# FFN hidden activations: token-to-feature transposition moved from TensorE to 16-bit DMA transposes, with new staging tiles and deferred steps

A Trainium2 kernel in Tile, reviewed for correctness before it was run.

## The reference

~~~python
import jax, jax.numpy as jnp
from jax import lax
import numpy as np
D_MODEL = 1024
BATCH = 1
SEQ = 256
DEPTH = 2
N_A_LAYERS = DEPTH // 2
N_B_LAYERS = DEPTH - N_A_LAYERS
D_FF = 2816
D_RNN = 1344
N_LRU_BLOCKS = 16
LRU_BLOCK = D_RNN // N_LRU_BLOCKS
CONV_WIDTH = 4
LRU_C = 8.0
N_HEADS = 16
HEAD_DIM = 64
D_ATTN = N_HEADS * HEAD_DIM
Q_BLOCK = 128
EPS = 1e-6
kernel_name = "yoco_rglru_forgetting_attention_macaron"
def rms_norm(x, g):
    xf = x.astype(jnp.float32)
    y = xf * lax.rsqrt(jnp.mean(xf * xf, axis=-1, keepdims=True) + EPS)
    return (y * g.astype(jnp.float32)).astype(x.dtype)
def swiglu(x, w_gate, w_up, w_down):
    return (jax.nn.silu(x @ w_gate) * (x @ w_up)) @ w_down
def causal_depthwise_conv(x, w, b):
    S = x.shape[1]
    xp = jnp.pad(x, ((0, 0), (CONV_WIDTH - 1, 0), (0, 0)))
    y = b
    for k in range(CONV_WIDTH):
        y = y + xp[:, k:k + S] * w[k]
    return y
def rg_lru(x, w_a, b_a, w_x, b_x, lam):
    Bn, S, _ = x.shape
    xb = x.reshape(Bn, S, N_LRU_BLOCKS, LRU_BLOCK)
    r = jax.nn.sigmoid(jnp.einsum('bsnc,ncd->bsnd', xb, w_a).reshape(Bn, S, D_RNN) + b_a)
    i = jax.nn.sigmoid(jnp.einsum('bsnc,ncd->bsnd', xb, w_x).reshape(Bn, S, D_RNN) + b_x)
    log_a = -LRU_C * r.astype(jnp.float32) * jax.nn.softplus(-lam.astype(jnp.float32))
    a = jnp.exp(log_a)
    u = jnp.sqrt(-jnp.expm1(2.0 * log_a)) * (i * x).astype(jnp.float32)
    def combine(c1, c2):
        a1, b1 = c1
        a2, b2 = c2
        return a1 * a2, a2 * b1 + b2
    _, h = lax.associative_scan(combine, (a, u), axis=1)
    return h.astype(x.dtype)
def recurrent_block(x, w_in, conv_w, conv_b, w_a, b_a, w_x, b_x, lam, w_out):
    gx = x @ w_in
    gate, rec = gx[..., :D_RNN], gx[..., D_RNN:]
    rec = causal_depthwise_conv(rec, conv_w, conv_b)
    rec = rg_lru(rec, w_a, b_a, w_x, b_x, lam)
    return (jax.nn.gelu(gate) * rec) @ w_out
def shared_kv(h, g, w_kv, w_f, b_f):
    Bn, S, _ = h.shape
    hn = rms_norm(h, g)
    kv = (hn @ w_kv).reshape(Bn, S, 2, N_HEADS, HEAD_DIM)
    k = kv[:, :, 0].transpose(0, 2, 1, 3)
    v = kv[:, :, 1].transpose(0, 2, 1, 3)
    log_f = jax.nn.log_sigmoid((hn @ w_f + b_f).astype(jnp.float32))
    c = jnp.cumsum(log_f, axis=1).transpose(0, 2, 1)
    return k, v, c
def forgetting_attention(xq, w_q, w_o, k, v, c):
    Bn, S, _ = xq.shape
    q = (xq @ w_q).reshape(Bn, S, N_HEADS, HEAD_DIM).transpose(0, 2, 1, 3) * (HEAD_DIM ** -0.5)
    outs = []
    for blk in range(S // Q_BLOCK):
        q0 = blk * Q_BLOCK
        end = q0 + Q_BLOCK
        logits = jnp.einsum('bhqd,bhkd->bhqk', q[:, :, q0:end], k[:, :, :end]).astype(jnp.float32)
        logits = logits + c[:, :, q0:end, None] - c[:, :, None, :end]
        qpos = q0 + jnp.arange(Q_BLOCK)
        kpos = jnp.arange(end)
        logits = jnp.where(kpos[None, :] <= qpos[:, None], logits, -jnp.inf)
        p = jax.nn.softmax(logits, axis=-1).astype(v.dtype)
        outs.append(jnp.einsum('bhqk,bhkd->bhqd', p, v[:, :, :end]))
    o = jnp.concatenate(outs, axis=2).transpose(0, 2, 1, 3).reshape(Bn, S, D_ATTN)
    return o @ w_o
def setup_inputs(seed: int = 0) -> dict:
    key = jax.random.key(seed)
    ks = iter(jax.random.split(key, 40))
    f32 = jnp.float32
    def nrm(shape, fan_in):
        return jax.random.normal(next(ks), shape, f32) * (fan_in ** -0.5)
    def gain(shape):
        return 1.0 + 0.05 * jax.random.normal(next(ks), shape, f32)
    def small(shape):
        return 0.02 * jax.random.normal(next(ks), shape, f32)
    L, NA, NB = DEPTH, N_A_LAYERS, N_B_LAYERS
    x = jax.random.normal(next(ks), (BATCH, SEQ, D_MODEL), f32)
    u = jax.random.uniform(next(ks), (NA, D_RNN), f32, minval=0.9, maxval=0.999)
    a0 = u ** (1.0 / LRU_C)
    rg_lambda = jnp.log(a0) - jnp.log1p(-a0)
    return {
        "x": x,
        "ffn1_pre_g": gain((L, D_MODEL)),
        "ffn1_w_gate": nrm((L, D_MODEL, D_FF), D_MODEL),
        "ffn1_w_up": nrm((L, D_MODEL, D_FF), D_MODEL),
        "ffn1_w_down": nrm((L, D_FF, D_MODEL), D_FF),
        "ffn1_post_g": gain((L, D_MODEL)),
        "mix_pre_g": gain((L, D_MODEL)),
        "mix_post_g": gain((L, D_MODEL)),
        "ffn2_pre_g": gain((L, D_MODEL)),
        "ffn2_w_gate": nrm((L, D_MODEL, D_FF), D_MODEL),
        "ffn2_w_up": nrm((L, D_MODEL, D_FF), D_MODEL),
        "ffn2_w_down": nrm((L, D_FF, D_MODEL), D_FF),
        "ffn2_post_g": gain((L, D_MODEL)),
        "rg_w_in": nrm((NA, D_MODEL, 2 * D_RNN), D_MODEL),
        "rg_conv_w": nrm((NA, CONV_WIDTH, D_RNN), CONV_WIDTH),
        "rg_conv_b": small((NA, D_RNN)),
        "rg_w_a": nrm((NA, N_LRU_BLOCKS, LRU_BLOCK, LRU_BLOCK), LRU_BLOCK),
        "rg_b_a": small((NA, D_RNN)),
        "rg_w_x": nrm((NA, N_LRU_BLOCKS, LRU_BLOCK, LRU_BLOCK), LRU_BLOCK),
        "rg_b_x": small((NA, D_RNN)),
        "rg_lambda": rg_lambda,
        "rg_w_out": nrm((NA, D_RNN, D_MODEL), D_RNN),
        "kv_norm_g": gain((D_MODEL,)),
        "w_kv": nrm((D_MODEL, 2 * D_ATTN), D_MODEL),
        "w_fgate": nrm((D_MODEL, N_HEADS), D_MODEL),
        "b_fgate": jax.random.uniform(next(ks), (N_HEADS,), f32, minval=1.0, maxval=4.0),
        "attn_w_q": nrm((NB, D_MODEL, D_ATTN), D_MODEL),
        "attn_w_o": nrm((NB, D_ATTN, D_MODEL), D_ATTN),
    }
def reference(x, ffn1_pre_g, ffn1_w_gate, ffn1_w_up, ffn1_w_down, ffn1_post_g,
              mix_pre_g, mix_post_g,
              ffn2_pre_g, ffn2_w_gate, ffn2_w_up, ffn2_w_down, ffn2_post_g,
              rg_w_in, rg_conv_w, rg_conv_b, rg_w_a, rg_b_a, rg_w_x, rg_b_x, rg_lambda, rg_w_out,
              kv_norm_g, w_kv, w_fgate, b_fgate, attn_w_q, attn_w_o):
    h = x
    k = v = c = None
    for layer in range(DEPTH):
        if layer == N_A_LAYERS:
            k, v, c = shared_kv(h, kv_norm_g, w_kv, w_fgate, b_fgate)
        f = swiglu(rms_norm(h, ffn1_pre_g[layer]), ffn1_w_gate[layer], ffn1_w_up[layer], ffn1_w_down[layer])
        h = h + 0.5 * rms_norm(f, ffn1_post_g[layer])
        hn = rms_norm(h, mix_pre_g[layer])
        if layer < N_A_LAYERS:
            j = layer
            m = recurrent_block(hn, rg_w_in[j], rg_conv_w[j], rg_conv_b[j], rg_w_a[j], rg_b_a[j],
                                rg_w_x[j], rg_b_x[j], rg_lambda[j], rg_w_out[j])
        else:
            j = layer - N_A_LAYERS
            m = forgetting_attention(hn, attn_w_q[j], attn_w_o[j], k, v, c)
        h = h + rms_norm(m, mix_post_g[layer])
        f = swiglu(rms_norm(h, ffn2_pre_g[layer]), ffn2_w_gate[layer], ffn2_w_up[layer], ffn2_w_down[layer])
        h = h + 0.5 * rms_norm(f, ffn2_post_g[layer])
    return h
_drawn_inputs = setup_inputs
def setup_inputs(seed=0):
    import zlib
    import numpy as np
    out = dict(_drawn_inputs(seed))
    spreads = {}
    factors = {'rg_b_a': 8.0, 'rg_b_x': 8.0}
    for name, (base, spread) in spreads.items():
        noise = np.random.default_rng([zlib.crc32(name.encode()), seed]).standard_normal(out[name].shape)
        drawn = base * np.exp(spread * noise) if base else spread * noise
        out[name] = __import__('jax').numpy.asarray(drawn.astype(out[name].dtype))
    for name, factor in factors.items():
        out[name] = (out[name] * factor).astype(out[name].dtype)
    return out
~~~

## The kernel before

This version passed the check below.

Parts that the change does not touch are left out, as marked.

~~~python
import math
from contextlib import ExitStack
import concourse.bass as bass
import concourse.tile as tile
from concourse import mybir
from concourse.masks import make_identity
from concourse._compat import with_exitstack
F32 = mybir.dt.float32
F32R = mybir.dt.float32r
BF16 = mybir.dt.bfloat16
AF = mybir.ActivationFunctionType
ALU = mybir.AluOpType
AX = mybir.AxisListType
P = 128
D = 1024
S = 256
DFF = 2816
DRNN = 1344
BLK = 84
RT = 126
NRT = 11
NH = 16
HD = 64
EPS = 1e-6
RAW = 5
WB = 9
HT = 5
LAG = 7
MID = 4
NEG = -1e30
LOAD = 1.9
LATE = 4.0
SHARE = 0.8
def width(i):
    return RT if i < 10 else BLK
@with_exitstack
def trunk_kernel(ctx: ExitStack, tc: tile.TileContext, A: dict, out: bass.AP):
    nc = tc.nc
    ctx.enter_context(nc.allow_non_contiguous_dma(reason="small blocks of the gate weights"))
    ctx.enter_context(tc.manual_schedule(engines={mybir.EngineType.PE}))
    cpool = ctx.enter_context(tc.tile_pool(name="const", bufs=1))
    wpool = ctx.enter_context(tc.tile_pool(name="w", bufs=1))
    hpool = ctx.enter_context(tc.tile_pool(name="h", bufs=1))
    spool = ctx.enter_context(tc.tile_pool(name="small", bufs=4))
    psum = ctx.enter_context(tc.tile_pool(name="psum", bufs=1, space=bass.MemoryType.PSUM))
    dram = ctx.enter_context(tc.tile_pool(name="dram", bufs=1, space=bass.MemoryType.DRAM))
    uid = [0]
    def nm(s):
        uid[0] += 1
        return f"{s}_{uid[0]}"
    def mmbank():
        return psum.tile([P, 512], F32, tag="mm", name=nm("mm"), bufs=4)
    def gtbank():
        return psum.tile([P, 512], F32, tag="gt", name=nm("gt"), bufs=2)
    def trbank():
        return psum.tile([P, 512], F32, tag="tr", name=nm("tr"), bufs=2)
    pace = {"t": 7.0}
    def tensor_work(n):
        pace["t"] += n * 0.445e-3
    pend = []
    queue = []
    purse = [0.0]
    def defer(n, fn):
        pend.append([n, fn])
    def tick():
        for p in list(pend):
            p[0] -= 1
            if p[0] < 0:
                pend.remove(p)
                p[1]()
        purse[0] = min(purse[0] + SHARE, SHARE)
        if state["p"] >= OPEN:
# ... lines 73 to 82 left out
    h = [hpool.tile([P, D], F32, tag=f"h{t}", name=f"h{t}") for t in range(2)]
    def load_h(t, a, b, q=nc.sync):
        q.dma_start(h[t][:, a * P:b * P], A["x"][0, t * P:(t + 1) * P, a * P:b * P])
    grow0 = spool.tile([P, 512], F32, tag="junk", name="grow0", bufs=1)[:16, :P]
    nc.scalar.dma_start(grow0, A["ffn1_pre_g"].rearrange("l (k p) -> (l k) p", p=P))
    ident = cpool.tile([P, P], F32, name="ident")
    make_identity(nc, ident)
    identr = cpool.tile([P, P], F32R, name="identr")
    nc.vector.tensor_copy(identr, ident)
    mhalf = cpool.tile([P, 1], F32, name="mhalf")
    nc.gpsimd.memset(mhalf, -0.5)
    warm = cpool.tile([P, 1], F32, name="warm")
    nc.scalar.activation(warm, mhalf, AF.Silu)
    def keep_busy(n):
        ps = trbank()
        for _ in range(n):
            nc.tensor.matmul(ps, nc.const_aps.tensor(1.0, (P, P), BF16), nc.const_aps.tensor(1.0, (P, 512), BF16),
                             start=True, stop=True)
    gT = cpool.tile([P, 56], F32, name="gT")
    def gains_T(rows, n, c):
        tp = trbank()
        nc.tensor.transpose(tp[:, :n], rows, ident[:n, :n])
        nc.vector.tensor_scalar(gT[:, c:c + n], tp[:, :n], 32.0, None, ALU.mult)
    GI = {("ffn1", 0): 0, ("ffn1", 1): 8, ("mix", 0): 16, ("mix", 1): 24,
          ("ffn2", 0): 32, ("ffn2", 1): 40, "kv": 48}
    xhi = hpool.tile([P, 8, S], F32R, name="xhi")
    xlo = hpool.tile([P, 8, S], F32R, name="xlo")
# ... lines 110 to 115 left out
    def new_raw():
        return wpool.tile([P, 1024], F32, tag="raw", name=nm("raw"), bufs=RAW)
    def load_raw(src, parts, n, pieces=1):
        v = new_raw()[:parts, :n]
        if len(src.shape) == 3:
            a, m = src.shape[1] // pieces, n // pieces
            for c in range(pieces):
                nc.sync.dma_start(v[:, c * m:(c + 1) * m].rearrange("p (a b) -> p a b", a=a),
                                  src[:, c * a:(c + 1) * a, :])
        else:
            nc.sync.dma_start(v, src)
        return v
    def split(rawv, parts, n, pieces=1, pin=False):
        u = Unit()
        hi = wpool.tile([P, 1024], F32R, tag="whi", name=nm("whi"), bufs=WB)
        lo = wpool.tile([P, 1024], F32R, tag="wlo", name=nm("wlo"), bufs=WB)
        m = n // pieces
        for c in range(0, n, m):
            up = nc.scalar.activation(hi[:parts, c:c + m], rawv[:, c:c + m], AF.Copy)
            if settled[0] or pin:
                tc.keep_in_program_order(up)
                settled[0] = False
            nc.vector.tensor_tensor(lo[:parts, c:c + m], rawv[:, c:c + m], hi[:parts, c:c + m].bitcast(F32), ALU.subtract)
        u.hi, u.lo = hi[:parts, :n], lo[:parts, :n]
        return u
    def mm3(ps, xh, xl, wh, wl, first, last):
        tensor_work(3 * wh.shape[1])
        nc.tensor.matmul(ps, xh, wh, start=first, stop=False)
        nc.tensor.matmul(ps, xh, wl, start=False, stop=False)
        nc.tensor.matmul(ps, xl, wh, start=False, stop=last)
    def mm3w(ps, wh, wl, xh, xl, first, last):
        tensor_work(3 * xh.shape[1])
        nc.tensor.matmul(ps, wh, xh, start=first, stop=False)
        nc.tensor.matmul(ps, wh, xl, start=False, stop=False)
        nc.tensor.matmul(ps, wl, xh, start=False, stop=last)
    def rstd_of(ss, n, f=1.0, add=nc.gpsimd):
        v = spool.tile([P, 1], F32, tag="nv", name=nm("nv"))
        add.tensor_scalar(v, ss[:, 0:1], ss[:, 1:2] if n == 2 else 0.0, D * EPS * f * f, ALU.add, ALU.add)
        r = spool.tile([P, 1], F32, tag="rstd", name=nm("rstd"), bufs=8)
        nc.gpsimd.tensor_tensor(r, v, mhalf, ALU.pow)
        return r
    def square_sum(src, acc, f=1.0):
        junk = spool.tile([P, D], BF16, tag="junk", name=nm("junk"), bufs=1)
        nc.scalar.activation(junk[:, :src.shape[1]], src, AF.Square, scale=f, accum_out=acc)
    def new_ss():
        return spool.tile([P, 2], F32, tag="ss", name=nm("ss"))
    def to_tp(src, n):
        tp = gtbank()
        for j in range(4):
            nc.tensor.transpose(tp[:, j * P:(j + 1) * P], src[:, n * 512 + j * P:n * 512 + (j + 1) * P], ident)
        return tp
    def x_upper(tp, dest, n):
        gi, xh, xl = dest
        xg = hpool.tile([P, 4, P], F32, tag="t1", name=nm("xg"), bufs=2)
        g = gT[:, gi + 4 * n:gi + 4 * n + 4].unsqueeze(2).to_broadcast([P, 4, P])
        nc.vector.tensor_tensor(xg, tp.rearrange("p (a b) -> p a b", a=4), g, ALU.mult)
        nc.scalar.activation(xh[:, 4 * n:4 * n + 4, :], xg, AF.Copy)
        return xg
    def x_lower(xg, dest, n):
        gi, xh, xl = dest
        nc.vector.tensor_tensor(xl[:, 4 * n:4 * n + 4, :], xg, xh[:, 4 * n:4 * n + 4, :].bitcast(F32), ALU.subtract)
    def to_x(tps, dest):
        with tc.high_priority():
# ... lines 179 to 181 left out
    def to_x_tiles(tps, dest):
# ... lines 183 to 185 left out
        with tc.high_priority():
            for k in range(8):
                src, g = operands(k)
                nc.scalar.activation(xh[:, k, :], src, AF.Copy, scale=g)
            for k in range(8):
                src, g = operands(k)
                nc.vector.scalar_tensor_tensor(xl[:, k, :], src, g, xh[:, k, :].bitcast(F32), ALU.mult, ALU.subtract)
    rs = [None, None]
    settled = [False]
# ... lines 195 to 198 left out
    def enter(t, dests, pf, gb, half, last=False, normed=False, wait=3):
        f = 1.0 / 16 if half else 1.0 / 32
        ss = new_ss()
        t1 = []
        urgent = tc.high_priority()
        urgent.__enter__()
        for n in range(2):
            square_sum(pf[n], ss[:, n:n + 1], f)
        for n in range(2):
            if n == 1 and last:
                r = rstd_of(ss, 2, f, nc.vector)
            t1.append(hpool.tile([P, 512], F32, tag="t1", name=nm("t1"), bufs=2))
            nc.vector.tensor_tensor(t1[n], pf[n], gb[:, n * 512:(n + 1) * 512], ALU.mult)
        if not last:
            r = rstd_of(ss, 2, f)
        sp, aq = nc.sync, nc.scalar
        pieces = [(n * 512, 512, None) for n in range(2)]
        if last:
            pieces = ([(0, 1024, sp)] if t == 0 else
                      [(0, 256, sp), (256, 256, aq), (512, 256, sp), (768, 256, aq)])
        for c, m, q in pieces:
            hn = h[t][:, c:c + m]
            for a in range(c, c + m, 512):
                n = min(m, 512)
                nc.vector.scalar_tensor_tensor(h[t][:, a:a + n], t1[a // 512][:, a % 512:a % 512 + n], r[:, 0:1],
                                               h[t][:, a:a + n], ALU.mult, ALU.add)
            if last:
# ... lines 226 to 237 left out
        def normed_x():
# ... lines 239 to 243 left out
            for n in range(2):
                hn.append(hpool.tile([P, 512], F32, tag="t1", name=nm("hn"), bufs=2))
                nc.vector.tensor_scalar(hn[n], h[t][:, n * 512:(n + 1) * 512], rs[t][:, 0:1], None, ALU.mult)
            def go():
                tps = []
                for n in range(2):
                    tp = gtbank()
                    for j in range(4):
                        nc.tensor.transpose(tp[:, j * P:(j + 1) * P], hn[n][:, j * P:(j + 1) * P], ident)
                    tps.append(tp)
                to_x_tiles(tps, dests[0])
            defer(6, go)
        if normed:
            norm()
            settled[0] = True
        else:
            defer(wait, inputs)
    def gain_bcast(src):
        gb = hpool.tile([P, D], F32, tag="gb", name=nm("gb"), bufs=1)
        nc.sync.dma_start(gb, src.partition_broadcast(P))
        return gb
    items = []
# ... lines 266 to 268 left out
    OPEN = 4
# ... lines 270 to 274 left out
    def prepare_next(must=False):
        i = state["p"]
        if i >= len(items) or i >= WB and done.get(i - WB, 0) < 2:
            assert not must, i
            return
        if n_q[0] + 3 < i < n_q[0] + 8 and state["a"] < i - near and not must:
            return
        if i not in landed:
            landed[i] = max(landed.get(i - 1, 4.0) + LOAD, pace["t"] if i < RAW else split_at[i - RAW] + LATE)
        if landed[i] > pace["t"] and not must:
            return
# ... lines 286 to 290 left out
    def slot(t, i):
        while state["p"] <= i:
            prepare_next(True)
        items[i][1](t, units[i])
        done[i] = done.get(i, 0) + (1 if t is not None else 2)
        if done[i] == 2:
            units.pop(i)
        tick()
    def run(n, lag_in=LAG, lag_out=LAG):
        s = state["a"]
        while state["b"] < n:
# ... lines 302 to 305 left out
            if a < n and a - b < lag:
                slot(0, a)
                state["a"] += 1
            else:
                slot(1, b)
                state["b"] += 1
    def proj_items(w, c0, nn, get_x, post, nk=8):
        kper = min(1024 // nn, 4)
        acc = {}
        for k0 in range(0, nk, kper):
            kn = min(kper, nk - k0)
            def fetch(k0=k0, kn=kn, pieces=1):
                return load_raw(w[k0 * P:(k0 + kn) * P, c0:c0 + nn].rearrange("(k p) n -> p k n", p=P), P, kn * nn, pieces)
            def prep(fetch=fetch, kn=kn):
                return split(fetch(), P, kn * nn)
# ... lines 321 to 333 left out
            if len(items) < OPEN:
                first_loads.append(fetch)
            items.append((prep, work))
    def pair_items(wa, wb, c0, nn, get_x, post):
        acc = {}
        for k0 in range(0, 8, 2):
            def prep(k0=k0):
                raw = new_raw()
                v = raw.rearrange("p (k s n) -> p k s n", k=2, s=2)
                for s, w in enumerate((wa, wb)):
                    nc.sync.dma_start(v[:, :, s, :], w[k0 * P:(k0 + 2) * P, c0:c0 + nn].rearrange("(k p) n -> p k n", p=P))
                return split(raw, P, 1024)
            def work(t, u, k0=k0):
# ... lines 347 to 351 left out
                if k0 == 6:
                    post(t, acc[t][:, :nn], acc[t][:, nn:2 * nn])
            items.append((prep, work))
    def row_items(w, widths, get_x, post, rows=2, rows0=2, late=False):
        acc = {}
        kept = [[], []]
        nk = len(widths)
        r0 = 0
        for k, kp in enumerate(widths):
            def prep(kp=kp, r0=r0, k=k):
                return split(load_raw(w[r0:r0 + kp, :], kp, D), kp, D, pin=late and k > 3)
            def work(t, u, k=k):
                if k == 0:
                    acc[t] = [mmbank(), mmbank()]
                m = rows if t == 1 else rows0
                if k >= nk - m:
                    kept[t].append((k, u))
                    if k < nk - 1:
                        return
                    todo = [(kk, uu, n) for n in range(2) for (kk, uu) in kept[t]]
                else:
                    todo = [(k, u, n) for n in range(2)]
                for (kk, uu, n) in todo:
                    mm3(acc[t][n], *get_x(t, kk), uu.hi[:, n * 512:(n + 1) * 512], uu.lo[:, n * 512:(n + 1) * 512],
                        kk == 0, kk == nk - 1)
                if k == nk - 1:
                    post(t, acc[t])
            items.append((prep, work))
            r0 += kp
    def ahead(i, fn):
        prep, work = items[i]
        def both():
            fn()
            return prep()
        items[i] = (both, work)
    def ffn_items(pool_of, wg, wu, wd, post_g, next_dests, last=False, normed=False):
        hid = {}
        sil = {}
        box = {}
        def hid_tiles(t):
            if t not in hid:
                hid[t] = (pool_of().tile([P, 22, P], F32R, tag=f"hhi{t}", name=nm("hhi"), bufs=1),
                          pool_of().tile([P, 22, P], F32R, tag=f"hlo{t}", name=nm("hlo"), bufs=1))
            return hid[t]
        def post_gate(c0, nn):
            def f(t, ps):
                s = pool_of().tile([P, 512], F32, tag="sil", name=nm("sil"), bufs=2)
                nc.scalar.activation(s[:, :nn], ps, AF.Silu, scale=rs[t][:, 0:1])
                sil[t] = s
            return f
        def post_up(c0, nn):
            alone = nn < 512
            made = []
            def f(t, ps):
                hh, hl = hid_tiles(t)
                s = sil[t][:, :nn]
                pr = pool_of().tile([P, 512], F32, tag="prod", name=nm("prod"), bufs=2)
                nc.vector.scalar_tensor_tensor(pr[:, :nn], ps, rs[t][:, 0:1], s, ALU.mult, ALU.mult)
                if alone:
                    moved = pool_of().tile([P, 512], F32R, tag="sil", name=nm("prr"), bufs=2)
                else:
                    moved = hpool.tile([P, 512], F32R, tag="t1", name=nm("prr"), bufs=2)
                nc.sync.dma_start(moved[:, :nn].bitcast(F32), pr[:, :nn])
                made.append((moved, hh, hl))
                if alone or t == 1:
                    todo = list(made)
                    made.clear()
                    defer(HT, lambda: [hidden_T(*m) for m in todo])
            def hidden_T(moved, hh, hl):
                tp = trbank()
                for j in range(nn // P):
                    nc.tensor.transpose(tp[:, j * P:(j + 1) * P].bitcast(F32R), moved[:, j * P:(j + 1) * P], identr)
                k0 = c0 // P
                hv = hh[:, k0:k0 + nn // P, :].rearrange("p a b -> p (a b)")
                lv = hl[:, k0:k0 + nn // P, :].rearrange("p a b -> p (a b)")
                nc.scalar.activation(hv, tp[:, :nn], AF.Copy)
                nc.vector.tensor_tensor(lv, tp[:, :nn], hv.bitcast(F32), ALU.subtract)
            return f
        i0 = len(items)
        for i in range(5):
            proj_items(wg, i * 512, 512, main_x, post_gate(i * 512, 512))
            proj_items(wu, i * 512, 512, main_x, post_up(i * 512, 512))
        last_up = post_up(2560, 256)
        def post_both(t, pg, pu):
            post_gate(2560, 256)(t, pg)
            last_up(t, pu)
        pair_items(wg, wu, 2560, 256, main_x, post_both)
        def load_gb():
            box["gb"] = gain_bcast(post_g)
        ahead(i0 + 24, load_gb)
        def post_down(t, accs):
            enter(t, next_dests(t), accs, box["gb"], True, last, normed)
        row_items(wd, [P] * 22, lambda t, k: (hid[t][0][:, k, :], hid[t][1][:, k, :]), post_down, 4 if last else 2)
        return i0
    def std_dests(gi):
        return lambda t: [main_dest(gi, t)]
    pools = {}
    def open_pool(key, name):
        cm = tc.tile_pool(name=name, bufs=1, reuse_waits="tile")
        pools[key] = cm.__enter__()
        return cm
    def other_gains():
        grow = spool.tile([P, 512], F32, tag="junk", name="grow", bufs=1)[:40, :P]
        for i, name in enumerate(("mix_pre_g", "ffn2_pre_g")):
            nc.gpsimd.dma_start(grow[16 * i:16 * i + 16, :], A[name].rearrange("l (k p) -> (l k) p", p=P))
        nc.gpsimd.dma_start(grow[32:40, :], A["kv_norm_g"].rearrange("(k p) -> k p", p=P))
        defer(5, lambda: gains_T(grow, 40, 16))
    def log1p_into(dst, e, pool, shape, tag):
        d = pool.tile(shape, F32, name=nm(tag))
        s = pool.tile(shape, F32, name=nm(tag))
        q = pool.tile(shape, F32, name=nm(tag))
        w = pool.tile(shape, F32, name=nm(tag))
        nc.vector.tensor_scalar(d, e, 2.0, None, ALU.add)
        nc.vector.reciprocal(d, d)
        nc.vector.tensor_tensor(s, e, d, ALU.mult)
        nc.vector.tensor_tensor(q, s, s, ALU.mult)
        nc.vector.tensor_scalar(w, q, 1.0 / 17.0, None, ALU.mult)
        for c in (15, 13, 11, 9, 7, 5, 3):
            nc.vector.scalar_tensor_tensor(w, w, 1.0 / c, q, ALU.add, ALU.mult)
        nc.vector.scalar_tensor_tensor(w, w, 1.0, s, ALU.add, ALU.mult)
        nc.vector.tensor_scalar(dst, w, 2.0, None, ALU.mult)
    rw_cm = tc.tile_pool(name="rgw", bufs=1)
    rw = rw_cm.__enter__()
    NP = 8 * NRT
    prow = rw.tile([NP, RT], F32, name="prow")
    par = rw.tile([RT, NP], F32, name="par")
    hb = rw.tile([RT, 2 * NRT], F32, name="hb")
    la = rw.tile([RT, NRT], F32, name="la")
    ex = rw.tile([RT, NRT], F32, name="ex")
    sp = rw.tile([RT, NRT], F32, name="sp")
    sp2 = rw.tile([RT, NRT], F32, name="sp2")
    sp4 = rw.tile([RT, NRT], F32, name="sp4")
    def rg_params_load():
        nc.gpsimd.memset(prow, 0.0)
        rows = [A["rg_conv_w"][0, i] for i in range(4)] + [A[n][0] for n in ("rg_conv_b", "rg_b_a", "rg_b_x", "rg_lambda")]
        for i, r in enumerate(rows):
            nc.gpsimd.dma_start(prow[i * NRT:i * NRT + 10, :], r[:10 * RT].rearrange("(t p) -> t p", p=RT))
            nc.gpsimd.dma_start(prow[i * NRT + 10:i * NRT + 11, :BLK], r[10 * RT:].rearrange("(t p) -> t p", p=BLK))
    def rg_params():
        tp = trbank()
        nc.tensor.transpose(tp[:RT, :NP], prow, ident[:NP, :NP])
        nc.vector.tensor_copy(par, tp[:RT, :NP])
        nc.vector.tensor_scalar(hb, par[:, 5 * NRT:7 * NRT], 0.5, None, ALU.mult)
        lam = par[:, 7 * NRT:8 * NRT]
        nc.scalar.activation(la, lam, AF.Abs)
        nc.scalar.activation(ex, la, AF.Exp, scale=-1.0)
        def rest():
# ... lines 499 to 502 left out
            nc.vector.tensor_scalar(sp4, sp, -4.0, None, ALU.mult)
        defer(1, rest)
    gw = {}
    fcm = open_pool("f", "ffn_a")
    ffn_items(lambda: pools["f"], A["ffn1_w_gate"][0], A["ffn1_w_up"][0], A["ffn1_w_down"][0], A["ffn1_post_g"][0],
              std_dests(GI[("mix", 0)]), normed=True)
    n_ffn1 = len(items)
    GCOLS = [(0, 512), (512, 512), (1024, DRNN - 1024)]
    rg = {}
    def w_in(c0, n, k0, kn):
        return A["rg_w_in"][0, k0 * P:(k0 + kn) * P, c0:c0 + n].rearrange("(k p) n -> p k n", p=P)
    gacc = {}
    toks = {}
    plain = []
    xcs, tt, th, yy = {}, {}, {}, {}
    def add_gate_unit(g, k0, kn):
        c0, nn = GCOLS[g]
        def prep():
            return split(load_raw(w_in(c0, nn, k0, kn), P, kn * nn), P, kn * nn)
        def work(t, u):
            if k0 == 0:
# ... lines 524 to 528 left out
            if k0 + kn == 8:
                if t not in toks:
                    toks[t] = pools["r"].tile([P, DRNN], F32, name=f"tok{t}")
                tok = toks[t][:, c0:c0 + nn]
                if (g, t) == (0, 0):
                    nc.scalar.activation(tok, ps, AF.Gelu_apprx_tanh)
                else:
                    nc.scalar.activation(tok, ps, AF.Copy)
                    plain.append(tok)
        rg[f"g{sum(n[0] == 'g' and n[1] != 'w' for n in rg)}"] = len(items)
        items.append((prep, work))
    def tiles_of(p):
        return [2 * p, 2 * p + 1] if p < 5 else [10]
    def pw(p):
        return RT if p < 5 else BLK
    def add_rec_units(p):
        tl = tiles_of(p)
        n = sum(width(i) for i in tl)
        c0 = DRNN + tl[0] * RT
        ks = [(0, 4), (4, 4)] if p < 5 else [(0, 8)]
        got = []
        for (k0, kn) in ks:
            def prep(k0=k0, kn=kn):
                return split(load_raw(w_in(c0, n, k0, kn), P, kn * n), P, kn * n)
            def work(t, u, k0=k0, kn=kn):
                got.append(u)
                if k0 + kn < 8:
                    return
                ps = mmbank()
                for j, i in enumerate(tl):
                    w = width(i)
                    for k in range(8):
                        uu, kk = got[k // kn], k % kn
                        o = kk * n + j * RT
                        mm3w(ps[:w, j * S:(j + 1) * S], uu.hi[:, o:o + w], uu.lo[:, o:o + w], xhi[:, k, :], xlo[:, k, :],
                             k == 0, k == 7)
                        if k == 3 or k == 7 and j == 0:
                            tick()
                conv(p, ps)
            rg[f"r{p}{'ab'[k0 // 4]}"] = len(items)
            items.append((prep, work))
    def conv(p, ps):
        tl, w = tiles_of(p), pw(p)
        if p >= 4:
            flush(("y", (p - 4) // 2))
        xc = pools["r"].tile([RT, 2, S], F32, tag="xc", name=nm("xc"), bufs=4)
# ... lines 575 to 578 left out
        def taps(j, i):
            for k in (2, 1, 0):
                s = 3 - k
                nc.vector.scalar_tensor_tensor(xc[:w, j, s:], ps[:w, j * S:(j + 1) * S - s],
                                               par[:w, k * NRT + i:k * NRT + i + 1], xc[:w, j, s:], ALU.mult, ALU.add)
        first = [(1.25, ("c", p), lambda j=j, i=i: taps(j, i)) for j, i in enumerate(tl)]
        n = max([i for i, q in enumerate(queue) if q[1][0] == "c"], default=-1)
        queue[n + 1:n + 1] = first
    def gw_unit(p):
        tl, w = tiles_of(p), pw(p)
        m = len(tl)
        n = m * RT if m == 2 else BLK
        box = {}
        def prep():
            v = box["w"] = rw.tile([P, 1024], F32, tag="gy", name=nm("gw"), bufs=6)[:w, :2 * m * n]
            nc.gpsimd.memset(v, 0.0)
            for g, name in enumerate(("rg_w_a", "rg_w_x")):
                src = A[name][0]
                o = g * m * n
                if m == 1:
                    nc.sync.dma_start(v[:, o:o + BLK], src[15])
                    continue
                nc.sync.dma_start(v[0:84, o:o + 84], src[3 * p])
                nc.sync.dma_start(v[84:126, o + 84:o + 168], src[3 * p + 1, 0:42, :])
                nc.sync.dma_start(v[0:42, o + n + 84:o + n + 168], src[3 * p + 1, 42:84, :])
                nc.sync.dma_start(v[42:126, o + n + 168:o + n + 252], src[3 * p + 2])
        def work():
            wv, xc = box["w"], xcs[p]
# ... lines 607 to 610 left out
            def gate(g, j, k, rows, start, stop):
                o = g * m * n + k * n + j * RT
                nc.tensor.matmul(ps[j][:w, g * S:(g + 1) * S], wv[rows, o:o + w], xc[rows, k, :], start=start, stop=stop,
                                 skip_group_check=True)
            for g in range(2):
                for j in range(m):
                    gate(g, j, j, slice(0, w), g == 0, m == 1)
            tick()
            if m == 2:
                for g in range(2):
                    gate(g, 0, 1, slice(0, 64), False, True)
                    gate(g, 1, 0, slice(64, w), False, True)
            th[p] = [pools["r"].tile([RT, 2, S], F32, tag=f"th{g}", name=nm("th"), bufs=3) for g in range(2)]
            for g in range(2):
# ... lines 625 to 631 left out
    def after_gates(p):
# ... lines 633 to 636 left out
        def zz():
            if p % 2 == 0:
                tt[p // 2] = pools["r"].tile([RT, 4, S], F32, tag="tt", name=nm("tt"), bufs=3)
# ... lines 640 to 647 left out
        def newton2():
            nc.vector.scalar_tensor_tensor(b, b, 2.0, z, ALU.subtract, ALU.mult)
            nc.vector.tensor_scalar(z, b, -2.0, -1.0, ALU.mult, ALU.add)
        s = m / 2
# ... lines 652 to 654 left out
    def batch(g):
# ... lines 656 to 673 left out
        def gate_T(t):
            tok = toks[t][:, 4 * g * RT:]
            tp = tps[t] = trbank()
            for j in range(len(pairs) * 2 if g < 2 else 3):
                w = width(4 * g + j)
                nc.tensor.transpose(tp[:w, j * P:(j + 1) * P], tok[:, j * RT:j * RT + w], ident)
        def product(t):
            y = ys[t] = pools["r"].tile([RT, 4, P], F32, tag="y", name=nm("y"), bufs=2)
            if t == 0:
                yy[g] = [rw.tile([P, 1024], F32R, tag="gy", name=nm("y"), bufs=6).rearrange("p (t a b) -> p t a b", t=2, a=4)
                         for _ in range(2)]
            for (a, b, w) in parts_of(g):
                tp = tps[t][:w, a * P:b * P].rearrange("p (a b) -> p a b", a=b - a)
                nc.vector.tensor_tensor(y[:w, a:b, :], tp, tt[g][:w, a:b, t * P:(t + 1) * P], ALU.mult)
                nc.scalar.activation(yy[g][0][:w, t, a:b, :], y[:w, a:b, :], AF.Copy)
        def low(t):
            yh, yl = yy[g]
            for (a, b, w) in parts_of(g):
                nc.vector.tensor_tensor(yl[:w, t, a:b, :], ys[t][:w, a:b, :], yh[:w, t, a:b, :].bitcast(F32), ALU.subtract)
        key = ("y", g)
        q = [(0.0, key, roots)]
        for p in pairs:
            s = len(tiles_of(p)) / 2
            q.append((1.3 * s, key, lambda p=p: u_of(p)))
            q += [(0.72, key, lambda p=p, j=j: scan(p, j)) for j in range(len(tiles_of(p)))]
        q.append((0.0, key, lambda: (gate_T(0), gate_T(1))))
        for t in range(2):
            q.append((0.7, key, lambda t=t: product(t)))
        for t in range(2):
            q.append((0.7, key, lambda t=t: low(t)))
        queue.extend(q)
    def parts_of(g):
        return [(0, 4, RT)] if g < 2 else [(0, 2, RT), (2, 3, BLK)]
    for g in range(2):
        for k0 in range(0, 8, 2):
# ... lines 709 to 718 left out
    RG_ORDER = ("0g0 0g1 0g2 0g3 0g4 0g5 0g6 0g7 1g0 1g1 r0 1g2 r1 gw0 1g3 1g4 r2 gw1 1g5 1g6 r3 gw2 1g7 "
                "0g8 0g9 0g10 r4 gw3 r5 1g8 gw4 1g9 1g10 gw5").split()
    OUT_ORDER = [0] * 8 + [1] * 6 + [0] * 3 + [1] * 5
# ... lines 722 to 730 left out
    row_items(A["rg_w_out"][0], [width(i) for i in range(NRT)], get_yy,
              lambda t, accs: enter(t, [main_dest(GI[("ffn2", 0)], t)], accs, gbox["mix0"], False))
    ahead(n_rg, load_gb("mix0", A["mix_post_g"][0]))
    n_wout = len(items)
    kv = {}
    zx = [None, None]
    def dests_l1(t):
        if t == 0:
            for i, s in enumerate(("hhi0", "hlo0")):
                z = pools["f"].tile([P, 22, P], F32R, tag=s, name=nm("z" + s[1:3]), bufs=1)
                zx[i] = z[:, :16, :].rearrange("p (k t) b -> p k t b", t=2)
        return [main_dest(GI[("ffn1", 1)], t), (GI["kv"], zx[0][:, :, t, :], zx[1][:, :, t, :])]
    ffn_items(lambda: pools["f"], A["ffn2_w_gate"][0], A["ffn2_w_up"][0], A["ffn2_w_down"][0], A["ffn2_post_g"][0], dests_l1)
    n_ffn2 = len(items)
    def kv_tiles():
        lp = ctx.enter_context(tc.tile_pool(name="kv", bufs=1, reuse_waits="tile"))
        kv["kT"] = lp.tile([P, NH // 2, S], F32, name="kT")
        kv["v"] = [lp.tile([P, D], F32, name=f"v{t}") for t in range(2)]
        kv["lf"] = [lp.tile([P, NH + 8], F32, name=f"lf{t}")[:, :NH] for t in range(2)]
        kv["cq"] = [lp.tile([P, NH], F32, name=f"cq{t}") for t in range(2)]
        kv["bfb"] = lp.tile([P, NH], F32, name="bfb")
        kv["triu"] = lp.tile([P, P], F32, name="triu")
        kv["one"] = lp.tile([P, 32], F32, name="one")[:, :1]
        kv["bias0"] = lp.tile([P, NH, P], F32, name="bias0")
        kv["rows"] = dram.tile([NH, S], F32, name="crows")
        kv["roots"] = dram.tile([1, S], F32, name="roots")
        kv["bias1"] = dram.tile([P, NH, S], F32, name="bias1d")
    def kv_constants():
        keep = tc.keep_in_program_order
        triu = kv["triu"]
        keep(nc.gpsimd.dma_start(kv["bfb"], A["b_fgate"].partition_broadcast(P)))
        keep(nc.gpsimd.memset(triu, 1.0))
        keep(nc.gpsimd.affine_select(out=triu, in_=triu, compare_op=ALU.is_ge, fill=0.0, base=0,
                                     pattern=[[1, P]], channel_multiplier=-1))
        keep(nc.gpsimd.memset(kv["one"], 1.0))
    def only_earlier(v):
        tc.keep_in_program_order(
            nc.gpsimd.affine_select(out=v, in_=v, compare_op=ALU.is_ge, fill=NEG, base=0,
                                    pattern=[[0, 4], [-1, P]], channel_multiplier=1))
    def key_rows(v, h0, nh, k):
        tc.keep_in_program_order(nc.gpsimd.dma_start(v, kv["rows"][h0:h0 + nh, k * P:(k + 1) * P].partition_broadcast(P)))
    parts_of_bias = {}
    def bias_rows(i):
        def f():
            if i == 0:
                key_rows(kv["bias1"][:, :, :P], 0, NH, 0)
            v = parts_of_bias[i] = pools["f"].tile([P, 512], F32, tag="sil", name=nm("bp"), bufs=2).rearrange(
# ... lines 778 to 789 left out
    def heads_T(ps, t, n, scale, dst):
        tok = pools["a"].tile([P, 512], F32, tag="pT", name=nm("htok"), bufs=4)
# ... lines 792 to 800 left out
    def root_rows():
# ... lines 802 to 804 left out
        kv["rb"] = pools["f"].tile([P, 512], F32, tag="prod", name="rb", bufs=2)[:, :S]
# ... lines 806 to 834 left out
    def post_f(t, ps):
        fp = pools["f"]
        z = fp.tile([P, NH], F32, tag="z", name=nm("z"), bufs=2)
        az = fp.tile([P, NH], F32, tag="az", name=nm("az"), bufs=2)
        lp = fp.tile([P, NH], F32, tag="lp", name=nm("lp"), bufs=2)
# ... lines 840 to 849 left out
    def running(t):
# ... lines 851 to 858 left out
        ct = pools["f"].tile([NH, P], F32, name=f"c{t}")
# ... lines 860 to 869 left out
    VCOLS = [(0, 344), (344, 340), (684, 340)]
    def v_items(c0, n, extra):
        nn = n + extra
        acc = {}
# ... lines 874 to 909 left out
    def att_tiles():
        ap = pools["a"]
        att["q"] = [ap.tile([P, NH // 2, P], F32, name=f"qT{t}") for t in range(2)]
        att["bias1"] = ap.tile([P, NH, S], F32, name="bias1")
        att["oh"] = [ap.tile([P, 8, P], F32R, name=f"oh{t}") for t in range(2)]
        att["ol"] = [ap.tile([P, 8, P], F32R, name=f"ol{t}") for t in range(2)]
    def attention(t):
# ... lines 917 to 922 left out
        G = NH // per
        def logits(hg):
# ... lines 925 to 935 left out
            if h0 % 8 == 0:
                box["sm"] = spool.tile([P, 8], F32, tag="sm", name=nm("sm"))
            for g in (hg, hg + 1):
                hds = range(g * per, (g + 1) * per)
                mx = spool.tile([P, 8], F32, tag="mx", name=nm("mx"))
                pe = ap.tile([P, per, w], F32, tag="pe", name=nm("pe"), bufs=3)
# ... lines 942 to 956 left out
        def turn(hg):
# ... lines 958 to 961 left out
            pT = box["pT", hg] = ap.tile([P, 4, P], F32, tag="pT", name=nm("pT"), bufs=4)
# ... lines 963 to 986 left out
    row_items(A["attn_w_o"][0], [P] * 8, lambda t, k: (att["oh"][t][:, k, :], att["ol"][t][:, k, :]),
              lambda t, accs: enter(t, [main_dest(GI[("ffn2", 1)], t)], accs, gbox["mix1"], False, wait=4),
              rows0=1, late=True)
    ahead(n_q[0] + 2, load_gb("mix1", A["mix_post_g"][1]))
# ... lines 991 to 993 left out
    ATT_ORDER = ("0 0 0 0 0 0 0 l0 0 1 n0 l0 1 1 t0 n0 1 l0 v0 1 t0 n0 l0 1 v0 n0 1 t0 l1 1 v0 t0 n1 l1 0 v0 "
# ... lines 995 to 1001 left out
    raws = [new_raw() for _ in range(OPEN)]
    def load_w(i, a, b, q=nc.sync):
        q.dma_start(raws[i][:, a * 512:b * 512].rearrange("p (k n) -> p k n", k=b - a),
                          A["ffn1_w_gate"][0, (2 * i + a) * P:(2 * i + b) * P, :512].rearrange("(k p) n -> p k n", p=P))
# ... lines 1006 to 1018 left out
    parts = [[wpool.tile([P, 1024], F32R, tag=s, name=nm(s), bufs=WB) for s in ("whi", "wlo")] for _ in range(OPEN)]
# ... lines 1020 to 1173 left out
_INS = ['x', 'ffn1_pre_g', 'ffn1_w_gate', 'ffn1_w_up', 'ffn1_w_down', 'ffn1_post_g', 'mix_pre_g', 'mix_post_g',
# ... lines 1175 to 1177 left out
_OUTS = [((1, 256, 1024), 'float32')]
def kernel(**inputs):
# ... lines 1180 to 1186 left out
    for name in _INS:
        a = _np.ascontiguousarray(inputs[name])
        arrays[f"in_{name}_dram"] = a
        args[name] = nc.dram_tensor(f"in_{name}_dram", a.shape, _mybir.dt.from_np(a.dtype), kind="ExternalInput").ap()
    outs = []
    for i, (shape, dtype) in enumerate(_OUTS):
        dt = _mybir.dt.from_np(_np.dtype(dtype))
        outs.append(nc.dram_tensor(f"out_{i}_dram", shape, dt, kind="ExternalOutput").ap())
# ... lines 1195 to 1200 left out
~~~

## The change

The product of the gate and up projections has to be turned from token-major to feature-major before the down projection. The change takes this off TensorE and PSUM: each fp32 product is split by GpSimd into planes of low and high 16-bit halves, and one crossbar DMA transpose turns all its 128-column blocks. A second GpSimd copy interleaves the halves back into fp32 inside the low-part tile, from which ScalarE and VectorE make the hi/lo float32r pair. Each token tile is handled on its own, and the steps are spread over later slots with `defer` so that no engine waits for the DMA.

~~~diff
--- before.py
+++ after.py
@@ -7,8 +7,9 @@
 from concourse._compat import with_exitstack
 F32 = mybir.dt.float32
 F32R = mybir.dt.float32r
 BF16 = mybir.dt.bfloat16
+U16 = mybir.dt.uint16
 AF = mybir.ActivationFunctionType
 ALU = mybir.AluOpType
 AX = mybir.AxisListType
 P = 128
@@ -23,9 +24,8 @@
 HD = 64
 EPS = 1e-6
 RAW = 5
 WB = 9
-HT = 5
 LAG = 7
 MID = 4
 NEG = -1e30
 LOAD = 1.9
@@ -399,34 +399,33 @@
                 nc.scalar.activation(s[:, :nn], ps, AF.Silu, scale=rs[t][:, 0:1])
                 sil[t] = s
             return f
         def post_up(c0, nn):
-            alone = nn < 512
-            made = []
             def f(t, ps):
                 hh, hl = hid_tiles(t)
                 s = sil[t][:, :nn]
                 pr = pool_of().tile([P, 512], F32, tag="prod", name=nm("prod"), bufs=2)
                 nc.vector.scalar_tensor_tensor(pr[:, :nn], ps, rs[t][:, 0:1], s, ALU.mult, ALU.mult)
-                if alone:
-                    moved = pool_of().tile([P, 512], F32R, tag="sil", name=nm("prr"), bufs=2)
-                else:
-                    moved = hpool.tile([P, 512], F32R, tag="t1", name=nm("prr"), bufs=2)
-                nc.sync.dma_start(moved[:, :nn].bitcast(F32), pr[:, :nn])
-                made.append((moved, hh, hl))
-                if alone or t == 1:
-                    todo = list(made)
-                    made.clear()
-                    defer(HT, lambda: [hidden_T(*m) for m in todo])
-            def hidden_T(moved, hh, hl):
-                tp = trbank()
-                for j in range(nn // P):
-                    nc.tensor.transpose(tp[:, j * P:(j + 1) * P].bitcast(F32R), moved[:, j * P:(j + 1) * P], identr)
-                k0 = c0 // P
-                hv = hh[:, k0:k0 + nn // P, :].rearrange("p a b -> p (a b)")
-                lv = hl[:, k0:k0 + nn // P, :].rearrange("p a b -> p (a b)")
-                nc.scalar.activation(hv, tp[:, :nn], AF.Copy)
-                nc.vector.tensor_tensor(lv, tp[:, :nn], hv.bitcast(F32), ALU.subtract)
+                halves = hpool.tile([P, 512], F32, tag="t1", name=nm("pl"), bufs=2).bitcast(U16)[:, :2 * nn]
+                nc.gpsimd.tensor_copy(halves.rearrange("p (h f) -> p h f", h=2),
+                                      pr[:, :nn].bitcast(U16).rearrange("p (f h) -> p h f", h=2))
+                defer(1, lambda: hidden_T(halves, hh, hl))
+            def hidden_T(halves, hh, hl):
+                m, k0 = nn // P, c0 // P
+                turned = hpool.tile([P, 512], F32, tag="t1", name=nm("pt"), bufs=2).bitcast(U16)[:, :2 * nn]
+                turned = turned.rearrange("p (a b) -> p a b", b=P)
+                nc.sync.dma_start(turned, halves, transpose=True)
+                hv = hh[:, k0:k0 + m, :].rearrange("p a b -> p (a b)")
+                lv = hl[:, k0:k0 + m, :].rearrange("p a b -> p (a b)")
+                def join():
+                    nc.gpsimd.tensor_copy(lv.bitcast(U16).rearrange("p (f h) -> p h f", h=2),
+                                          turned.rearrange("p (h a) b -> p h (a b)", h=2))
+                def parts():
+                    x = lv.bitcast(F32)
+                    nc.scalar.activation(hv, x, AF.Copy)
+                    nc.vector.tensor_tensor(lv, x, hv.bitcast(F32), ALU.subtract)
+                defer(3, join)
+                defer(6, parts)
             return f
         i0 = len(items)
         for i in range(5):
             proj_items(wg, i * 512, 512, main_x, post_gate(i * 512, 512))
~~~

## The check

The check is the build for the chip, then a run in the instruction-level simulator with its race detector on. The run must end, and the outputs must be finite and agree with the reference within bounds. The ways it can end:

A. it passes
B. a data race: two accesses to the same memory (SBUF, PSUM or DRAM) that nothing orders, a PSUM bank conflict among them
C. a semaphore race: a wait that different increments can meet, or an increment or clear that is not ordered with a wait and can change what the wait sees
D. deadlock or hang: instructions wait on each other for ever, whether the build finds the cycle, the simulator stops, or the run times out
E. NaN or inf turns up in an output or on the way
F. wrong values: finite, but they differ from the reference by more than the check allows
G. a read of memory that was never written or still holds another tile's data, or an access out of bounds
H. the build refuses the kernel: no space, an operand or instruction that the hardware rules do not allow, or a check of the builder such as low-precision accumulation
I. the chip stops the program with an error

## The review, before the run

**Slots of tag `t1` (highest risk).** `hpool` tag `t1` has `bufs=2`. Each product now takes two tiles from it: `halves` in `post_up`, and `turned` in `hidden_T`. `halves` is released only when `nc.sync.dma_start(turned, halves, transpose=True)` has read it, and that DMA is the first write of `turned`. So each product must hold both slots at once. The first writes must come as H, T, H, T. If they come as H, H, T, both slots hold `halves` tiles, neither can be released, and the build finds a cycle.

`halves` is written inside the slot's work, while `turned` waits for `defer(1, ...)`. `tick()` runs after the work. At the post's own tick the counter goes 1→0, and at the next slot's tick it goes 0→−1 and fires. The next slot's work is therefore traced before `turned`. Two posts in adjacent slots give H, H, T.

**When posts are adjacent.** An FFN has 8 units for each of five 512-wide chunks, then 4 pair units. Posts fall at units 7, 15, 23, 31, 39 and 43. `run` alternates `slot(1, b)`, `slot(0, b + lag)`.
- Lag 7: post (1,39) falls between slots (0,45) and (0,46). Post (1,8i+7) comes three slots before (0,8i+15). The order H, T, H, T holds, and the earlier `join` can run ahead of the waiting transpose.
- Lag 4: `slot(0,42)`, `slot(1,39)`, `slot(0,43)`. Post (1,39) and post (0,43) are adjacent, so token 1's `halves` and token 0's `halves` fill both slots before token 1's `turned`.

`LAG = 7` and `MID = 4` stand together, and `run` takes `lag_in` and `lag_out`. A middle lag of 4 fits, although the lines that choose it are not shown. Units 39–43 of 66 lie in the middle of a run. The old code sent the 256-wide chunk through tag `sil` (`if alone:`), which kept its staging tile out of `t1`; the new code drops that.

**Transpose legality.** The DMA is on SP (HWDGE), has a 2-byte dtype, 128 source partitions and an SBUF destination. This meets the constraints in the Trainium skill's "DMA: Bandwidth & Descriptors". The 3-D destination `[128, 2m, 128]` relies on the builder accepting blocked output; this is not shown elsewhere in the visible code. All transposes use one queue.

**Layout.** With `turned[q, h*m+j, b] = halves[b, (h*m+j)*128+q]`, `join` puts half h of `pr[b, j*128+q]` at u16 index `(j*128+b)*2+h`. That is the right feature-major fp32 word. At nn=256 the shapes give 4 blocks, also consistent.

**float32r producer.** `join` writes `lv.bitcast(U16)` into a tile that feeds float32r matmuls. VectorE rewrites all of it as F32R before any matmul reads it. A check that looks at every writer of the tile could object; one that looks at the last writer would not.

**Numerics.** The GpSimd u16 copies stay exact even through fp32, since 65535 < 2^24. The in-place subtract reads and writes the same address per element. The rounding of hi and lo is as before.

**Ordering of hidden tiles.** A post at tick T gives the transpose at T+1, `join` at T+5 and `parts` at T+8. Rows 20 and 21 are first read at unit 65, 22 own slots later. No unwritten read.

**`prod`, `sil`, PSUM.** `pr` is released by the GpSimd copy, with no dependence on TensorE. `trbank` use falls. The accumulation flags are unchanged.

**Races.** Every access goes through Tile tiles and views, so the bitcast views are ordered.

Least trust: `halves` and `turned` sharing the two `t1` slots with `defer(1, ...)` between them.

A 0.28, B 0.02, C 0.01, D 0.47, E 0.01, F 0.04, G 0.02, H 0.14, I 0.01

Forecast: D

## The result

The version deadlocked.

~~~text
DeadlockException: Deadlock detected!
Tile gb_441_2413 (needed by I-2414, InstDMACopy from kernel.py::263) is waiting for a slot of tag 'gb' of pool 'h' (bufs=1); all of that tag's slots are held by gb_123_647.
Tile pt_247_1251 (needed by I-1252, InstDmaTransposeAnt from kernel.py::416) is waiting for a slot of tag 't1' of pool 'h' (bufs=2); all of that tag's slots are held by pl_240_1229, pl_246_1247.
Tile raw_344_1749 (needed by I-1750, InstDMACopy from kernel.py::123) is waiting for a slot of tag 'raw' of pool 'w' (bufs=5); all of that tag's slots are held by raw_327_1663, raw_330_1675, raw_333_1687, raw_336_1699, raw_339_1711.
If the tiles on a line above must be live at the same time, raise bufs= for their tag or give some of them another tag.
  line 1194, in kernel: with _tile.TileContext(nc) as tc:
~~~

## The repair

A later version passed the same check. Against the failing version:

~~~diff
--- before.py
+++ after.py
@@ -400,33 +400,32 @@
                 sil[t] = s
             return f
         def post_up(c0, nn):
             def f(t, ps):
                 hh, hl = hid_tiles(t)
                 s = sil[t][:, :nn]
                 pr = pool_of().tile([P, 512], F32, tag="prod", name=nm("prod"), bufs=2)
                 nc.vector.scalar_tensor_tensor(pr[:, :nn], ps, rs[t][:, 0:1], s, ALU.mult, ALU.mult)
                 halves = hpool.tile([P, 512], F32, tag="t1", name=nm("pl"), bufs=2).bitcast(U16)[:, :2 * nn]
+                turned = pr.bitcast(U16)[:, :2 * nn].rearrange("p (a b) -> p a b", b=P)
                 nc.gpsimd.tensor_copy(halves.rearrange("p (h f) -> p h f", h=2),
                                       pr[:, :nn].bitcast(U16).rearrange("p (f h) -> p h f", h=2))
-                defer(1, lambda: hidden_T(halves, hh, hl))
-            def hidden_T(halves, hh, hl):
+                defer(1, lambda: hidden_T(halves, turned, hh, hl))
+            def hidden_T(halves, turned, hh, hl):
                 m, k0 = nn // P, c0 // P
-                turned = hpool.tile([P, 512], F32, tag="t1", name=nm("pt"), bufs=2).bitcast(U16)[:, :2 * nn]
-                turned = turned.rearrange("p (a b) -> p a b", b=P)
                 nc.sync.dma_start(turned, halves, transpose=True)
                 hv = hh[:, k0:k0 + m, :].rearrange("p a b -> p (a b)")
                 lv = hl[:, k0:k0 + m, :].rearrange("p a b -> p (a b)")
                 def join():
-                    nc.gpsimd.tensor_copy(lv.bitcast(U16).rearrange("p (f h) -> p h f", h=2),
+                    nc.gpsimd.tensor_copy(halves.rearrange("p (f h) -> p h f", h=2),
                                           turned.rearrange("p (h a) b -> p h (a b)", h=2))
                 def parts():
-                    x = lv.bitcast(F32)
+                    x = halves.bitcast(F32)
                     nc.scalar.activation(hv, x, AF.Copy)
                     nc.vector.tensor_tensor(lv, x, hv.bitcast(F32), ALU.subtract)
                 defer(3, join)
                 defer(6, parts)
             return f
         i0 = len(items)
         for i in range(5):
             proj_items(wg, i * 512, 512, main_x, post_gate(i * 512, 512))
             proj_items(wu, i * 512, 512, main_x, post_up(i * 512, 512))
~~~

## Which parts matter

Each of these was run through the same check:

- only the part of the repair at lines 409 to 415 (from `nc.gpsimd.tensor_copy(halves.rearrange("p (h f) -> p h f", h=2),`) of the failing version: was refused by the build ("DOES NOT COMPILE: [INTERNAL_ERROR] [NCC_INLA001] Unhandled exception with message: === BIR verification failed === / Reason: Instruction output is consumed by FP32r matmult I-1261 but is not rounded to FP32r / Instruction: I-409")
- only the part of the repair at lines 420 to 423 (from `nc.gpsimd.tensor_copy(lv.bitcast(U16).rearrange("p (f h) -> p h f", h=`) of the failing version: deadlocked, as before

## Why

**The fault.** Each product takes two tiles of tag `t1`, which has `bufs=2`. The first is `halves`, allocated and written by GpSimd inside the slot's work in `post_up`. The second is `turned`, allocated in `hidden_T`, which runs later through `defer(1, lambda: hidden_T(halves, hh, hl))`. The only reader of `halves` is `nc.sync.dma_start(turned, halves, transpose=True)`, and that instruction is also the first write of `turned`. So `halves` can be released only after a second `t1` slot has been obtained.

`defer(1, ...)` survives one `tick()`. At the post's own tick the counter goes from 1 to 0, and at the next slot's tick it goes to −1 and fires. The next slot's work is therefore traced before `turned`. If that work is another post, the order in the tag is halves, halves, turned.

**How the message follows.** In code order the tiles are `pl_240_1229`, then `pl_246_1247`, then `pt_247_1251`. Had `pl_240`'s transpose been traced before `pl_246`, its `pt` tile would have had to be first written before `pl_246` was. That same write would have let `pl_240` go. Since `pl_240` still holds its slot, `pt_247` is its transpose output. The number next after 246 also agrees with the deferred call firing in the tick that follows the second post.

- `pt_247` waits for a slot held by the two earlier tiles.
- `pl_240` waits for the DMA that writes `pt_247`.
- `pl_246` waits for its own transpose, whose output comes later still in the tag.

No release is possible.

**The other two lines of the message.** `gb_123` was traced long before `gb_441`. A `gb` tile is read in `enter`, after the down projection, which needs the hidden tiles that the stuck transpose feeds. That explains its line if it is this FFN's gain. The `raw` line has five earlier holders; the message does not say what blocks their splits. The repair changes neither tag and passes, so both lines are consequences.

**The repair.** Lines 409 to 415 remove the deadlock. `turned` becomes a view of `pr`, whose `prod` slot is already held, so the transpose needs no new slot and the cycle loses its edge. GpSimd has read `pr` before the DMA overwrites it, and Tile orders the two. This is a cure: no `bufs` was raised, and a product now takes one `t1` tile instead of two.

Run alone, those lines no longer deadlock but are refused: "Instruction output is consumed by FP32r matmult I-1261 but is not rounded to FP32r". The failing version therefore held a second fault behind the first. `join` wrote raw 16-bit halves into `lv`, a float32r tile read by matmuls, and the verifier objected although `parts` later rewrites all of it.

Lines 420 to 423 move `join` and `x` to `halves`, leaving `lv` with a rounding writer only. Run alone they deadlock as before, so they do not remove the cycle over the slots. Both parts are needed to pass.

**Not settled.** The lines that choose the lag and part of `tick` are left out. Which two posts met, for instance token 1's unit 39 and token 0's unit 43 at a lag of 4, is not shown. Putting `turned` under its own tag was not run; by the second fault it would still need lines 420 to 423 or another way to keep the raw write out of `lv`.

## On a chip

The deadlock is in Tile's slot allocation and is raised when the `TileContext` closes, so there is no program to run on a chip; this rests on the tool message and the code. Whether the unrounded write to `lv` behind it would do harm on silicon is not shown, because the build refuses it.

## The review in hindsight

The review was right in letter and cause. The deciding step was to ask what frees `halves`: "that DMA is the first write of `turned`. So each product must hold both slots at once." It then counted `defer(1, ...)` through two ticks to reach the order H, H, T, which is the pair of `pl` holders and the `pt` waiter of the message.

The adjacency of two posts rested on "A middle lag of 4 fits", with the lines that choose the lag left out above. The run shows that two posts met but does not confirm that lag.

One doubt was left open that the code could have tipped: "A check that looks at every writer of the tile could object; one that looks at the last writer would not." The run of lines 409 to 415 alone shows that the check did object, with `parts` rewriting the tile. In the version before, `hh` and `hl` were written only by instructions with F32R outputs. That the new `join` broke this pattern was reason to give H more weight as a second fault. It would not have changed the ending, because the deadlock is raised first.

## What to carry to other kernels

When a step reads one tile and first writes another tile of the same tag, each trip needs both slots at once. Write out the tag's first writes in traced order, with every deferred call placed at the tick where it fires, and see whether N producers can fill N slots before the first consumer. Letting the result land in a tile already held removes the need for the second slot. A deadlock can hide a later refusal: here a non-rounding write into a tile read by float32r matmuls was refused even though a rounding write followed it.
